# A change to a kernel

A Trainium2 kernel in raw Bass. Each change is traced through the code before it is run; then its result is given, and at the end why.

## The inputs

From the reference program:

~~~python
D_MODEL = 1024
BATCH = 1
SEQ = 1024
DEPTH = 2
GRID_W = 64
CTX_LEN = 256
ROPE_THETA = 10000.0
Q_BLOCK = 128
EPS = 1e-6
HALF_WIDTH = D_MODEL // 2
A_HEAD_DIM = 64
A_HEADS = HALF_WIDTH // A_HEAD_DIM
A_KV_HEADS = 2
A_WIDTH = A_HEADS * A_HEAD_DIM
A_KV_WIDTH = A_KV_HEADS * A_HEAD_DIM
B_HEAD_DIM = 128
B_HEADS = HALF_WIDTH // B_HEAD_DIM
B_WIDTH = B_HEADS * B_HEAD_DIM
B_CONV = 3
B_CHUNK = 128
IN_EVEN = A_WIDTH + 2 * A_KV_WIDTH + 4 * B_WIDTH + 4 * B_HEADS
MIX_EVEN = A_WIDTH + B_WIDTH
C_HEAD_DIM = 64
C_V_DIM = 2 * C_HEAD_DIM
C_HEADS = HALF_WIDTH // C_V_DIM
C_WIDTH = C_HEADS * C_V_DIM
D_HEADS = 4
D_Q_LORA = 256
D_KV_LORA = 128
D_NOPE = 64
D_ROPE = 32
D_V_DIM = HALF_WIDTH // D_HEADS
D_WIDTH = D_HEADS * D_V_DIM
IN_ODD = 3 * C_WIDTH + D_Q_LORA + D_KV_LORA + D_ROPE
MIX_ODD = C_WIDTH + D_WIDTH
N_EXPERTS = 32
N_GROUPS = 4
TOP_K = 2
D_EXPERT = 512
MOE_BLOCK = 128
kernel_name = "hybrid_gqa_mlstm_diffattn_mla_moe_prefix_dit"
~~~

The reference program's inputs, by name, type and shape:

~~~text
x: float32 [1, 1024, 1024]
c: float32 [1, 1024]
ctx: float32 [1, 256, 1024]
c_ctx: float32 [1024]
w_ada: float32 [2, 1024, 6144]
b_ada: float32 [2, 6144]
g_mix: float32 [2, 1024]
g_ffn: float32 [2, 1024]
e_w_in: float32 [1, 1024, 2832]
e_w_out: float32 [1, 1024, 1024]
e_g_q: float32 [1, 64]
e_g_k: float32 [1, 64]
e_conv_w: float32 [1, 3, 1024]
e_conv_b: float32 [1, 1024]
e_b_gates: float32 [1, 16]
e_g_h: float32 [1, 512]
o_w_in: float32 [1, 1024, 1952]
o_w_out: float32 [1, 1024, 1024]
o_g_qc: float32 [1, 64]
o_g_kc: float32 [1, 64]
o_lam: float32 [1, 4, 64]
o_g_sub: float32 [1, 128]
o_g_cq: float32 [1, 256]
o_w_uq: float32 [1, 256, 384]
o_g_ckv: float32 [1, 128]
o_w_ukv: float32 [1, 128, 768]
o_g_qd: float32 [1, 96]
o_g_kd: float32 [1, 96]
w_router: float32 [1024, 32]
b_router: float32 [32]
w1: float32 [2, 32, 1024, 512]
w3: float32 [2, 32, 1024, 512]
w2: float32 [2, 32, 512, 1024]
~~~

## The kernel

This version passes the check below. Parts that the changes do not touch are left out, as marked.

~~~python
# ... lines 1 to 3 stand in the diff
from concourse import mybir
F32 = mybir.dt.float32
I32 = mybir.dt.int32
U32 = mybir.dt.uint32
F32R = mybir.dt.float32r
ALU = mybir.AluOpType
ACT = mybir.ActivationFunctionType
AX = mybir.AxisListType
P = 128
D = 1024
KD = D // P
SEQ, CTX = 1024, 256
T = SEQ + CTX
# ... lines 17 to 22 left out
BH, BD = 4, 128
# ... lines 24 to 27 left out
DK = DN + DR
CW = CH * CV
IN_ODD = 3 * CW + DQL + DKL + DR
# ... lines 31 to 37 stand in the diff
        self.sem, self.base, self.k = nc.alloc_semaphore(name), 0, 0
    def up(self, k=1):
        self.k += k
        return self.sem, k
    def now(self):
        return self.sem, self.base + self.k
    def turn(self, i, per):
        if i is None:
            return
        self.start = self.base + self.k if not hasattr(self, "start") or self.start is None else self.start
        self.base, self.k, self.per = self.start + i * per, 0, per
    def turned(self, turns):
        assert self.k == self.per, (self.k, self.per)
        self.base, self.k, self.start = self.start + turns * self.per, 0, None
# ... lines 52 to 56 left out
    for _ in range(3):
# ... lines 58 to 72 left out
def modulation(nc, g, A, L):
    NB = 4
    NCH = 2 * 6 * D // 512
    RING, LOW_RING = 4, 2
    with nc.cleanup_on_exit():
        last = nc.alloc_sbuf_tensor("wa_last", [P, KD * 512], F32)
# ... lines 79 to 83 left out
        th = nc.alloc_sbuf_tensor("th", [P, 2 * KD], F32)
        cs = nc.alloc_sbuf_tensor("cs", [P, 2, KD], F32)
        cs4 = nc.alloc_sbuf_tensor("cs4", [P, 4, KD], F32R)
        hi = nc.alloc_sbuf_tensor("wa_hi", [P, RING, 512], F32R)
        lo = nc.alloc_sbuf_tensor("wa_lo", [P, LOW_RING, 512], F32R)
        both = nc.alloc_sbuf_tensor("mod_both", [P, 2, 4, 2], F32)
# ... lines 90 to 96 left out
        w_in = [nc.alloc_semaphore(f"w_in{b}") for b in range(NB)]
# ... lines 98 to 100 left out
        used, hi_ready, lo_ready = (nc.alloc_semaphore("mod_" + n) for n in ("used", "hi_ready", "lo_ready"))
# ... lines 102 to 130 left out
            def _(pool):
                pool.dma_start(g.x_dram[0:CTX, :], A["ctx"].rearrange("b t d -> (b t) d")).then_inc(x_copied, 16)
                pool.dma_start(g.x_dram[CTX:T, :], A["x"].rearrange("b t d -> (b t) d")).then_inc(x_copied, 16)
                pool.wait_ge(x_copied, 32)
# ... lines 135 to 244 left out
    for first, second, op, at in ((cos, sin, ALU.subtract, 0), (sin, cos, ALU.add, 1)):
# ... lines 246 to 251 left out
def walk_tiles(eng, tile, c=None, per=0):
# ... lines 253 to 265 left out
    first = isinstance(i, int) and i == 0 and h == 0
    return first, final, final and h == 1, (i, 0) if h else (i - 1, 1), (i + 1, 0) if h else (i, 1)
def modulation_of(g, layer, i, h, k):
    kind = 1 if isinstance(i, int) and i == 0 else 0
# ... lines 270 to 277 left out
        hT = nc.alloc_sbuf_tensor("hT", [P, 2, KD, P], F32)
        S = Shared()
        qk = nc.alloc_sbuf_tensor("qk", [P, QK], F32)
        S.sq = nc.alloc_sbuf_tensor("sq", [P, QK], F32)
        S.nrm = nc.alloc_sbuf_tensor("nrm", [P, QK], F32)
        qkr = S.sq
        S.ra = nc.alloc_sbuf_tensor("ra", [P, AH + AKV, AD // 2], F32)
        S.rb = nc.alloc_sbuf_tensor("rb", [P, AH + AKV, AD // 2], F32)
        vo = nc.alloc_sbuf_tensor("vo", [P, 2 * BW], F32)
        S.ss = nc.alloc_sbuf_tensor("hn_ss", [P, 16], F32)
        S.r = nc.alloc_sbuf_tensor("hn_r", [P, 16], F32)
        S.s1 = nc.alloc_sbuf_tensor("hn_s1", [P, 16], F32)
        S.s2 = nc.alloc_sbuf_tensor("hn_s2", [P, 16], F32)
# ... lines 291 to 294 left out
        def s(name):
            return nc.alloc_semaphore("ep_" + name)
        x_sq, xh_ready = s("x_sq"), s("xh_ready")
        x_in = [s("x_in0"), s("x_in1")]
        t_done, h_act, h_dve = s("t_done"), s("h_act"), s("h_dve")
# ... lines 300 to 307 left out
            def _(sp):
                for h in range(2):
                    sp.dma_start(x[:, h, :], g.x_dram[h * P:(h + 1) * P, :]).then_inc(x_in[h], 16)
                with sp.Fori(0, PAIRS - 1) as j:
                    for h in range(2):
                        sp.wait_ge(t_done, j * 4 + 2 * h + 2)
                        sp.dma_start(x[:, h, :], g.x_dram[bass.ds(j * 256 + (2 + h) * P, P), :]).then_inc(x_in[h], 16)
            @block.gpsimd
            def _(pool):
                pool.memset(zeros[:, :], 0.0).then_inc(zeroed, 1)
                pool.wait_ge(zeroed, 1)
                rows = g.y_dram.rearrange("(b p) d -> p b d", p=P)
                for half in range(2):
                    pool.dma_start(rows[:, :, half * 512:(half + 1) * 512],
                                   zeros[:, :].unsqueeze(1).to_broadcast([P, MAXB, 512])).then_inc(filled, 16)
                pool.wait_ge(filled, 32)
# ... lines 324 to 499 left out
    def s(name):
        return nc.alloc_semaphore("ml_" + name)
# ... lines 502 to 674 left out
                def own():
                    dve.wait_ge(*c.now())
# ... lines 677 to 809 left out
    def s(name):
        return nc.alloc_semaphore(tag + name)
# ... lines 812 to 816 left out
        ps_t = nc.alloc_psum_tensor(tag + "ps_t", [P, 512], F32)
# ... lines 818 to 820 left out
        mixed, t_done, t_out, o_done, o_out = s("mixed"), s("t_done"), s("t_out"), s("o_done"), s("o_out")
        def walk(eng, visit, start=None, own=None, per_job=0):
# ... lines 823 to 940 left out
                def own():
                    dve.wait_ge(*c.now())
# ... lines 943 to 994 left out
        self.turns, self.ntiles, self.scale, self.jobs, self.stage = turns, ntiles, scale, jobs, stage
# ... lines 996 to 1014 left out
        mm = pe.matmul(ps[:, k * P:(k + 1) * P], col[:, k:k + 1].to_broadcast([P, P]), g.ident, start=True, stop=True)
# ... lines 1016 to 1019 left out
    def s(name):
        return nc.alloc_semaphore(tag + name)
# ... lines 1022 to 1024 left out
    for _, kind in tiles:
        if kind not in kinds:
# ... lines 1027 to 1031 left out
        rows = nc.alloc_sbuf_tensor(tag + "rows", [P, NROW, D], F32)
# ... lines 1033 to 1047 left out
        w_in = [s(f"w_in{n}") for n in range(4)]
# ... lines 1049 to 1085 left out
                def own():
                    pool.wait_ge(*pc.now())
# ... lines 1088 to 1203 left out
                def own():
                    dve.wait_ge(*c.now())
# ... lines 1206 to 1250 left out
    M.heads, M.rows = BH, L.hb[:, :, :]
# ... lines 1252 to 1261 left out
    def s(name):
        return nc.alloc_semaphore("op_" + name)
# ... lines 1264 to 1266 left out
        hT = nc.alloc_sbuf_tensor("op_hT", [P, 2, KD, P], F32)
        qk = nc.alloc_sbuf_tensor("op_qk", [P, QK], F32)
        S = Shared()
        S.sq, S.nrm, gains = L.spare[:, 0:QK], L.spare[:, QK:2 * QK], L.spare[:, 2 * QK:3 * QK]
        gqk = gains.rearrange("p (n d) -> p n d", d=CD)
        qkr = S.sq
        S.ra = nc.alloc_sbuf_tensor("op_ra", [P, NH, CD // 2], F32)
        S.rb = nc.alloc_sbuf_tensor("op_rb", [P, NH, CD // 2], F32)
        S.ss = nc.alloc_sbuf_tensor("op_ss", [P, 16], F32)
        S.r = nc.alloc_sbuf_tensor("op_r", [P, 16], F32)
        S.s1 = nc.alloc_sbuf_tensor("op_s1", [P, 16], F32)
        S.s2 = nc.alloc_sbuf_tensor("op_s2", [P, 16], F32)
# ... lines 1279 to 1281 left out
        w_in, x_sq, xh_ready, g_in = s("w_in"), s("x_sq"), s("xh_ready"), s("g_in")
        x_in = [s("x_in0"), s("x_in1")]
        t_done, h_act, h_dve = s("t_done"), s("h_act"), s("h_dve")
# ... lines 1285 to 1289 left out
            def _(sp):
                for k in range(KD):
                    sp.dma_start(w[:, k, :], A["o_w_in"][0, k * P:(k + 1) * P, :]).then_inc(w_in, 16)
                for name, (at, width) in GO.items():
                    src = A[name].rearrange("a b d -> a (b d)") if name == "o_lam" else A[name]
                    sp.dma_start(L.go[:, at:at + width], src.partition_broadcast(P)).then_inc(g_in, 16)
                for h in range(2):
                    sp.dma_start(x[:, h, :], g.x_dram[h * P:(h + 1) * P, :]).then_inc(x_in[h], 16)
                with sp.Fori(0, PAIRS - 1) as j:
                    for h in range(2):
                        sp.wait_ge(t_done, j * 4 + 2 * h + 2)
                        sp.dma_start(x[:, h, :], g.x_dram[bass.ds(j * 256 + (2 + h) * P, P), :]).then_inc(x_in[h], 16)
# ... lines 1302 to 1445 left out
    def s(name):
        return nc.alloc_semaphore("ol_" + name)
# ... lines 1448 to 1455 left out
        S = Shared()
        S.sq, S.nrm = L.spare[:, 0:2 * NH * DK], L.spare[:, 2 * NH * DK:4 * NH * DK]
        S.ra = nc.alloc_sbuf_tensor("ol_ra", [P, NH, DR // 2], F32)
        S.rb = nc.alloc_sbuf_tensor("ol_rb", [P, NH, DR // 2], F32)
        S.ss, S.r, S.s1, S.s2 = (nc.alloc_sbuf_tensor("ol_" + n, [P, 2 * NT], F32) for n in ("ss", "r", "s1", "s2"))
        e12 = nc.alloc_sbuf_tensor("ol_e12", [P, 2], F32)
        ps_t = nc.alloc_psum_tensor("ol_ps_t", [P, 512], F32)
        ps_u = nc.alloc_psum_tensor("ol_ps_u", [P, 3, 512], F32)
        ps_x = nc.alloc_psum_tensor("ol_ps_x", [P, 2, 2, 512], F32)
        c = Count(nc, "ol_dve_step")
        w_in, lam_sum, lam_exp = s("w_in"), s("lam_sum"), s("lam_exp")
        zs_ready, t_done, t_out, u_done, u_act, u_dve = s("zs_ready"), s("t_done"), s("t_out"), s("u_done"), s("u_act"), s("u_dve")
        qk_ready, x_done, x_act, x_dve = s("qk_ready"), s("x_done"), s("x_act"), s("x_dve")
        def walk(eng, turn, c=None, per=0):
            with eng.Fori(0, PAIRS - 1) as i:
                if c:
                    c.turn(i, per)
                turn(i, False)
            if c:
                c.turned(PAIRS - 1)
            turn(PAIRS - 1, True)
        with nc.Block() as block:
            @block.sync
            def _(sp):
                sp.dma_start(wuq[:, :, :], A["o_w_uq"][0].rearrange("(k p) n -> p k n", p=P)).then_inc(w_in, 16)
                sp.dma_start(wukv[:, :], A["o_w_ukv"][0]).then_inc(w_in, 16)
# ... lines 1482 to 1546 left out
                def own():
                    dve.wait_ge(*c.now())
# ... lines 1549 to 1631 left out
def odd_mix(g, A, L):
    M = Shared()
# ... lines 1634 to 1636 left out
    M.heads, M.rows = CH, L.cat[:, :, 0:CW]
# ... lines 1638 to 1642 left out
def route(nc, g, A, layer, R, nt):
    tag = f"rt{layer}_"
    n, m = nt * NE, nt * NG
    def s(name):
        return nc.alloc_semaphore(tag + name)
    with nc.cleanup_on_exit():
        def sb(name, cols, dt=F32):
# ... lines 1650 to 1664 stand in the diff
        consts, tok_ready, assigned, counted, placed, cleared, scattered, listed = (
            s("consts"), s("tok_ready"), s("assigned"), s("counted"), s("placed"), s("cleared"), s("scattered"), s("listed"))
        def ge(ap):
            return ap[:, 0:n].rearrange("p (a e) -> p a e", e=PER)
        def te(ap):
            return ap[:, 0:n].rearrange("p (t e) -> p t e", e=NE)
        with nc.Block() as block:
            @block.gpsimd
# ... lines 1673 to 1679 stand in the diff
                pool.wait_ge(tok_ready, 1)
                pool.wait_ge(cleared, 16)
                pool.wait_ge(placed, 1)
                for k in range(2 * nt):
                    pool.indirect_dma_start(out=R.list_dram, out_offset=bass.IndirectOffsetOnAxis(slot_i[:, k:k + 1].bitcast(U32), 0),
# ... lines 1685 to 1697 stand in the diff
                pe.matmul(ps_a[:, 0:n], g.consts[:, 2 * P:3 * P], tmp[:, 0:n], start=True, stop=True)
                pe.matmul(ps_b[:, 0:n], g.ones, tmp[:, 0:n], start=True, stop=True).then_inc(counted, 1)
            @block.vector
            def _(dve):
                def own():
# ... lines 1703 to 1709 stand in the diff
                    dve.tensor_reduce(top2, src3, AX.X, ALU.max).then_inc(*c.up())
                    own()
                    dve.tensor_tensor(one3, src3, top2.unsqueeze(2).to_broadcast(wide), ALU.is_equal).then_inc(*c.up())
                    own()
                    key3 = key[:, 0:groups * count].rearrange("p (a e) -> p a e", e=count)
                    dve.tensor_tensor(key3, one3, down[:, PER - count:PER].unsqueeze(1).to_broadcast(wide), ALU.mult).then_inc(*c.up())
                    own()
                    dve.tensor_reduce(best[:, 0:groups], key3, AX.X, ALU.max).then_inc(*c.up())
                    own()
                    dve.tensor_tensor(one3, key3, best[:, 0:groups].unsqueeze(2).to_broadcast(wide), ALU.is_equal).then_inc(*c.up())
# ... lines 1720 to 1741 left out
                for k in range(2):
                    dve.tensor_tensor(R.gate[:, 0:nt, k], gs[:, k * nt:(k + 1) * nt], gs[:, 3 * nt:4 * nt], ALU.mult).then_inc(*c.up())
                dve.wait_ge(counted, 1)
                dve.tensor_tensor(key[:, 0:n], ps_a[:, 0:n], tmp[:, 0:n], ALU.subtract).then_inc(*c.up())
                dve.memset(sel[:, 0:NE], 0.0).then_inc(*c.up())
                for t in range(1, nt):
                    own()
                    dve.tensor_tensor(sel[:, t * NE:(t + 1) * NE], sel[:, (t - 1) * NE:t * NE], ps_b[:, (t - 1) * NE:t * NE], ALU.add).then_inc(*c.up())
# ... lines 1750 to 1777 stand in the diff
                    own()
                    dve.tensor_tensor(te(one), te(one), te(key), ALU.mult).then_inc(*c.up())
# ... lines 1780 to 1786 stand in the diff
                own()
# ... lines 1788 to 1942 stand in the diff
        return nc.alloc_semaphore(tag + name)
    with nc.cleanup_on_exit():
        kinds = sorted({sec[2] for sec in M.sections})
        rows = nc.alloc_sbuf_tensor(tag + "rows", [P, len(kinds), D], F32)
        x = nc.alloc_sbuf_tensor(tag + "x", [P, 4, D], F32)
        y = nc.alloc_sbuf_tensor(tag + "y", [P, 4, 2, D], F32)
        ps = nc.alloc_psum_tensor(tag + "ps", [P, 2, D], F32)
# ... lines 1950 to 1952 left out
        pairs = []
        for count, tile0, kind in M.sections:
            pairs += [(tile0 + 2 * j, kind) for j in range(count)]
        with nc.Block() as block:
            @block.sync
            def _(sp):
                for n, (tile, kind) in enumerate(pairs):
                    for h in range(2):
                        b, use = 2 * (n % 2) + h, n // 2
                        if use:
                            sp.wait_ge(x_st[b], 16 * use)
                        sp.dma_start(x[:, b, :], M.x_rows(tile + h)).then_inc(x_in[b], 16)
            @block.gpsimd
            def _(pool):
                for n, (tile, kind) in enumerate(pairs):
                    for h in range(2):
                        b = 2 * (n % 2) + h
                        if n > 1:
                            pool.wait_ge(x_new, 2 * (n - 2) + h + 1)
                        for k in range(2):
                            pool.indirect_dma_start(out=y[:, b, k, :], out_offset=None, in_=R.y_dram,
                                                    in_offset=bass.IndirectOffsetOnAxis(R.dest[:, 2 * (tile + h) + k:2 * (tile + h) + k + 1].bitcast(U32), 0)).then_inc(y_in[b], 16)
            @block.tensor
            def _(pe):
                for n, kind in enumerate(kinds):
                    broadcast_rows(pe, g, ps[:, n, :], g.mod[:, layer * 48 + V_G2 * KD:layer * 48 + V_G2 * KD + KD, kind], row_mm)
            @block.scalar
            def _(act):
                for n, (tile, kind) in enumerate(pairs):
                    for h in range(2):
                        b = 2 * (n % 2) + h
                        act.wait_ge(x_new, 2 * n + h + 1)
                        act.dma_start(R.final(tile + h), x[:, b, :]).then_inc(x_st[b], 16)
                for b in range(4):
                    act.wait_ge(x_st[b], 16 * len(pairs[b // 2::2]))
            @block.vector
            def _(dve):
                def own():
                    dve.wait_ge(*c.now())
# ... lines 1992 to 1995 left out
                for n, (tile, kind) in enumerate(pairs):
                    for h in range(2):
                        b, use = 2 * (n % 2) + h, n // 2
                        y0, y1 = y[:, b, 0, :], y[:, b, 1, :]
                        dve.wait_ge(y_in[b], 32 * (use + 1))
# ... lines 2001 to 2004 left out
                        dve.tensor_tensor(y0, y0, rows[:, kinds.index(kind), :], ALU.mult).then_inc(*c.up())
                        own()
                        dve.wait_ge(x_in[b], 16 * (use + 1))
# ... lines 2008 to 2027 stand in the diff
    g.x_dram = nc.dram_tensor("x_stream", (T, D), F32, kind="Internal").ap()
    g.consts = nc.alloc_sbuf_tensor("consts_sb", [P, NCONST], F32)
    g.ident = g.consts[:, 0:P]
    g.ones = g.consts[:, P:2 * P]
    g.cols = nc.alloc_sbuf_tensor("cols", [P, COLS_B], F32)
    g.mod = nc.alloc_sbuf_tensor("mod", [P, 96, 2], F32)
    g.gain = nc.alloc_sbuf_tensor("gain", [P, 2, 2, KD, 2], F32)
    g.rope = nc.alloc_sbuf_tensor("rope_sb", [P, NT, 96], F32)
    g.gbc = nc.alloc_sbuf_tensor("gbc", [P, GB_N], F32)
    g.broadcasts = [(n, g.gbc[:, GB[n][0]:GB[n][0] + GB[n][1]]) for n in GB]
    g.bc = {n: g.gbc[:, GB[n][0]:GB[n][0] + GB[n][1]] for n in GB}
# ... lines 2039 to 2045 stand in the diff
    with nc.cleanup_on_exit():
        L = Shared()
        L.qT = nc.alloc_sbuf_tensor("qT", [P, 4, T], F32)
        L.kT = nc.alloc_sbuf_tensor("kT", [P, T], F32)
        L.v = nc.alloc_sbuf_tensor("v", [P, NT, AKW], F32)
        L.gates = nc.alloc_sbuf_tensor("gates", [P, NT, 4 * BH], F32)
        L.zT = nc.alloc_sbuf_tensor("zT", [P, 8, T], F32)
        with nc.cleanup_on_exit():
            L.w = nc.alloc_sbuf_tensor("w", [P, KD, IN_EVEN], F32)
            L.w_in = nc.alloc_semaphore("e_w_in_loaded")
# ... lines 2056 to 2060 left out
        if only is None or 2 in only:
# ... lines 2062 to 2068 left out
        M = even_mix(g, A, L)
# ... lines 2070 to 2073 left out
    if upto in (5, 6, 7):
        return
    with nc.cleanup_on_exit():
# ... lines 2077 to 2102 left out
        M = odd_mix(g, A, L)
# ... lines 2104 to 2106 left out
    R.final = lambda t: out[0, t * P:(t + 1) * P, :]
    ffn(nc, g, A, 1, M, R, NTL, upto)
def places(vectors):
    at, out = 0, {}
# ... lines 2111 to 2122 left out
    consts = np.concatenate([np.eye(P, dtype=np.float32), np.ones((P, P), np.float32), upper, lower,
                             (upper - 1) * np.float32(BIG), (lower - 1) * np.float32(BIG)], axis=1)
# ... lines 2125 to 2133 left out
    return consts, np.concatenate(rope, axis=1).astype(np.float32)
# ... lines 2135 to 2141 left out
    consts, rope = constants()
# ... lines 2143 to 2152 left out
~~~

## The check

Each version is built for the chip and then run in the instruction-level simulator with its race detector on. The run must end, and the outputs must be finite and agree with the reference within bounds. A version can fail by a data race, a semaphore race, a deadlock, NaN or inf, wrong values, a read of memory that it has not written, or a refusal by the build. The simulator fills memory that was never written with NaN and refuses most reads of bytes that still belong to an earlier tile. The race detector takes semaphore waits and drains, with what follows from them, as order. Queue order serves between TensorE's matmuls and transposes, except in the row-tile case below; on another engine it does not order a compute instruction's write after an earlier compute instruction's read, whatever the distance. It also counts as data races, when nothing orders them, two engines on one PSUM bank and 32-partition quadrant, reads included; two matmuls from different row tiles of one tiling mode into one bank and quadrant; and two Pool instructions in which different Q7 cores both read or both write the same 16 partitions, the cores being counted from each operand's start partition. A wait on an engine's compute instruction covers its earlier compute instructions. Most reads of SBUF or PSUM bytes last written under another tensor's name are refused, padding included.

## Change 1, to the kernel above

~~~diff
--- before.py
+++ after.py
@@ -1,3 +1,4 @@
+import math
 from contextlib import ExitStack
 import numpy as np
 import concourse.bass as bass
@@ -31,7 +32,12 @@
 LAM_INIT = 0.8 - 0.6 * float(np.exp(-0.3))
 NE, NG, DE = 32, 4, 512
 PER = NE // NG
-MAXB = 2 * T // P + NE - 1
+HALF = P // 2
+NPAIR = NE // 2
+MAXB = 2 * T // HALF + NPAIR - 1
+LISTW = MAXB + 1
+RING = 16
+PER_PAIR = 12
 BIG = 1e30
 class Count:
     def __init__(self, nc, name):
@@ -1650,15 +1656,18 @@
             return nc.alloc_sbuf_tensor(tag + name, [P, cols], dt)
         sel, one1, one2, key, tmp = (sb(x, n) for x in ("sel", "one1", "one2", "key", "tmp"))
         m1, m2, top, best = (sb(x, m) for x in ("m1", "m2", "top", "best"))
-        down, number = sb("down", PER), sb("number", NE)
+        down = sb("down", PER)
         gs = sb("gs", 4 * nt)
         blocks, ends, ones_e = sb("blocks", NE), sb("ends", NE), sb("ones_e", NE)
         blk_i = sb("blk_i", NE, I32)
+        rounds, first, index = sb("rounds", NPAIR), sb("first", NPAIR), sb("index", NPAIR)
+        half = sb("half", NE)
         place, place_i, lo, hi = sb("place", 2 * nt), sb("place_i", 2 * nt, I32), sb("lo", 2 * nt, I32), sb("hi", 2 * nt, I32)
         lo_f, hi_f = sb("lo_f", 2 * nt), sb("hi_f", 2 * nt)
         slot_i = sb("slot_i", 2 * nt, I32)
+        rank_f, sixty_f = sb("rank_f", 2 * nt), sb("sixty_f", 2 * nt)
         tok = sb("tok", nt, I32)
-        zero = sb("zero", MAXB, I32)
+        zero = sb("zero", LISTW, I32)
         ps_a = nc.alloc_psum_tensor(tag + "ps_a", [P, 512], F32)
         ps_b = nc.alloc_psum_tensor(tag + "ps_b", [P, 512], F32)
         c = Count(nc, tag + "dve_step")
@@ -1673,7 +1682,9 @@
             def _(pool):
                 pool.iota(down[:, :], pattern=[[-1, PER]], base=PER, channel_multiplier=0,
                           allow_small_or_imprecise_dtypes=True).then_inc(consts, 1)
-                pool.iota(number[:, :], pattern=[[1, NE]], base=0, channel_multiplier=0,
+                pool.iota(index[:, :], pattern=[[1, NPAIR]], base=0, channel_multiplier=0,
+                          allow_small_or_imprecise_dtypes=True).then_inc(consts, 1)
+                pool.iota(half[:, :].rearrange("p (n h) -> p n h", h=2), pattern=[[0, NPAIR], [HALF, 2]], base=0, channel_multiplier=0,
                           allow_small_or_imprecise_dtypes=True).then_inc(consts, 1)
                 pool.memset(zero[:, :], 0).then_inc(consts, 1)
                 pool.iota(tok[:, :], pattern=[[P, nt]], base=0, channel_multiplier=1).then_inc(tok_ready, 1)
@@ -1685,13 +1696,15 @@
                                             in_=tok[:, k // 2:k // 2 + 1], in_offset=None).then_inc(scattered, 16)
             @block.sync
             def _(sp):
-                sp.wait_ge(consts, 3)
+                sp.wait_ge(consts, 4)
                 sp.dma_start(R.list_dram.rearrange("(p b) o -> p (b o)", p=P), zero[:, :]).then_inc(cleared, 16)
-                load_expert(sp, A, layer, R, 0, 0)
-                sp.wait_ge(scattered, 16 * 2 * nt)
-                sp.dma_start(R.list[:, :], R.list_dram.rearrange("(p b) o -> p (b o)", p=P)).then_inc(listed, 16)
-                load_expert(sp, A, layer, R, 1, 1)
-                sp.wait_ge(listed, 16)
+                for q in range(RING):
+                    load_chunk(sp, A, layer, R, 2 * (q // PER_PAIR), q // PER_PAIR, q % PER_PAIR)
+            @block.scalar
+            def _(act):
+                act.wait_ge(scattered, 16 * 2 * nt)
+                act.dma_start(R.list[:, :], R.list_dram.rearrange("(p b) o -> p (b o)", p=P)).then_inc(listed, 16)
+                act.wait_ge(listed, 16)
             @block.tensor
             def _(pe):
                 pe.wait_ge(assigned, 1)
@@ -1703,7 +1716,7 @@
                     dve.wait_ge(*c.now())
                 dve.memset(ones_e[:, :], 1.0).then_inc(*c.up())
                 dve.tensor_tensor(te(sel), R.scores[:, 0:nt, :], g.bc["b_router"].unsqueeze(1).to_broadcast([P, nt, NE]), ALU.add).then_inc(*c.up())
-                dve.wait_ge(consts, 3)
+                dve.wait_ge(consts, 4)
                 def first_of(src3, top2, one3, count, groups):
                     wide = [P, groups, count]
                     own()
@@ -1750,28 +1763,31 @@
                 own()
                 dve.tensor_tensor(blocks[:, :], sel[:, n - NE:n], ps_b[:, n - NE:n], ALU.add).then_inc(*c.up())
                 own()
-                dve.tensor_scalar(blk_i[:, :], blocks[:, :], float(P - 1), None, ALU.add).then_inc(*c.up())
-                own()
-                dve.tensor_scalar(blk_i[:, :], blk_i[:, :], 7, None, ALU.logical_shift_right).then_inc(*c.up())
-                own()
-                dve.tensor_scalar(blocks[:, :], blk_i[:, :], 1.0, None, ALU.max).then_inc(*c.up())
-                own()
-                dve.tensor_tensor_scan(ends[:, :], ones_e[:, :], blocks[:, :], 0.0, ALU.mult, ALU.add).then_inc(*c.up())
-                own()
-                dve.tensor_tensor(ends[:, :], ends[:, :], blocks[:, :], ALU.subtract).then_inc(*c.up())
-                own()
-                dve.tensor_tensor(number[:, :], ends[:, :], number[:, :], ALU.subtract).then_inc(*c.up())
-                own()
-                dve.scalar_tensor_tensor(out=number[:, :], in0=number[:, :], scalar=16.0, in1=blocks[:, :], op0=ALU.mult, op1=ALU.add).then_inc(*c.up())
-                own()
-                dve.tensor_scalar(number[:, :], number[:, :], -1.0, None, ALU.add).then_inc(*c.up())
-                own()
-                pairs = number[:, :].rearrange("p (n h) -> p n h", h=2)
-                dve.scalar_tensor_tensor(out=R.table[:, :].unsqueeze(2), in0=pairs[:, :, 1:2], scalar=512.0, in1=pairs[:, :, 0:1],
-                                         op0=ALU.mult, op1=ALU.add).then_inc(*c.up())
+                dve.tensor_scalar(blk_i[:, :], blocks[:, :], float(HALF - 1), None, ALU.add).then_inc(*c.up())
+                own()
+                dve.tensor_scalar(blk_i[:, :], blk_i[:, :], 6, None, ALU.logical_shift_right).then_inc(*c.up())
+                own()
+                dve.tensor_copy(blocks[:, :], blk_i[:, :]).then_inc(*c.up())
+                own()
+                dve.tensor_reduce(rounds[:, :], blocks[:, :].rearrange("p (n h) -> p n h", h=2), AX.X, ALU.max).then_inc(*c.up())
+                own()
+                dve.tensor_scalar(rounds[:, :], rounds[:, :], 1.0, None, ALU.max).then_inc(*c.up())
+                own()
+                dve.tensor_tensor_scan(ends[:, 0:NPAIR], ones_e[:, 0:NPAIR], rounds[:, :], 0.0, ALU.mult, ALU.add).then_inc(*c.up())
+                own()
+                dve.tensor_tensor(first[:, :], ends[:, 0:NPAIR], rounds[:, :], ALU.subtract).then_inc(*c.up())
+                own()
+                dve.tensor_tensor(index[:, :], first[:, :], index[:, :], ALU.subtract).then_inc(*c.up())
+                own()
+                dve.scalar_tensor_tensor(out=index[:, :], in0=index[:, :], scalar=32.0, in1=rounds[:, :], op0=ALU.mult, op1=ALU.add).then_inc(*c.up())
+                own()
+                dve.tensor_scalar(R.table[:, 0:NPAIR], index[:, :], -1.0, None, ALU.add).then_inc(*c.up())
+                dve.tensor_copy(R.table[:, NPAIR:NPAIR + 1], ends[:, NPAIR - 1:NPAIR]).then_inc(*c.up())
                 dve.tensor_tensor(key[:, 0:n], key[:, 0:n], sel[:, 0:n], ALU.add).then_inc(*c.up())
-                own()
-                dve.scalar_tensor_tensor(out=te(key), in0=ends[:, :].unsqueeze(1).to_broadcast([P, nt, NE]), scalar=float(P), in1=te(key),
+                dve.scalar_tensor_tensor(out=blocks[:, :].rearrange("p (n h) -> p n h", h=2), in0=first[:, :].unsqueeze(2).to_broadcast([P, NPAIR, 2]),
+                                         scalar=float(P), in1=half[:, :].rearrange("p (n h) -> p n h", h=2), op0=ALU.mult, op1=ALU.add).then_inc(*c.up())
+                own()
+                dve.scalar_tensor_tensor(out=te(key), in0=blocks[:, :].unsqueeze(1).to_broadcast([P, nt, NE]), scalar=2048.0, in1=te(key),
                                          op0=ALU.mult, op1=ALU.add).then_inc(*c.up())
                 pl = place[:, :].rearrange("p (t k) -> p t k", k=2)
                 for k, one in enumerate((one1, one2)):
@@ -1780,7 +1796,19 @@
                     own()
                     dve.tensor_reduce(pl[:, :, k], te(one), AX.X, ALU.add).then_inc(*c.up())
                 own()
-                dve.tensor_copy(R.dest[:, 0:2 * nt], place[:, :]).then_inc(*c.up())
+                dve.tensor_copy(place_i[:, :], place[:, :]).then_inc(*c.up())
+                own()
+                dve.tensor_scalar(lo[:, :], place_i[:, :], 2047, None, ALU.bitwise_and).then_inc(*c.up())
+                dve.tensor_scalar(hi[:, :], place_i[:, :], 11, None, ALU.logical_shift_right).then_inc(*c.up())
+                own()
+                dve.tensor_copy(rank_f[:, :], lo[:, :]).then_inc(*c.up())
+                dve.tensor_scalar(lo[:, :], lo[:, :], 6, None, ALU.logical_shift_right).then_inc(*c.up())
+                dve.tensor_copy(hi_f[:, :], hi[:, :]).then_inc(*c.up())
+                own()
+                dve.tensor_copy(sixty_f[:, :], lo[:, :]).then_inc(*c.up())
+                dve.tensor_tensor(rank_f[:, :], rank_f[:, :], hi_f[:, :], ALU.add).then_inc(*c.up())
+                own()
+                dve.scalar_tensor_tensor(out=R.dest[:, 0:2 * nt], in0=sixty_f[:, :], scalar=float(HALF), in1=rank_f[:, :], op0=ALU.mult, op1=ALU.add).then_inc(*c.up())
                 own()
                 dve.tensor_scalar(lo[:, :], R.dest[:, 0:2 * nt], P - 1, None, ALU.bitwise_and).then_inc(*c.up())
                 dve.tensor_scalar(hi[:, :], R.dest[:, 0:2 * nt], 7, None, ALU.logical_shift_right).then_inc(*c.up())
@@ -1788,155 +1816,199 @@
                 dve.tensor_copy(lo_f[:, :], lo[:, :]).then_inc(*c.up())
                 dve.tensor_copy(hi_f[:, :], hi[:, :]).then_inc(*c.up())
                 own()
-                dve.scalar_tensor_tensor(out=slot_i[:, :], in0=lo_f[:, :], scalar=float(MAXB), in1=hi_f[:, :], op0=ALU.mult, op1=ALU.add).then_inc(*c.up())
+                dve.scalar_tensor_tensor(out=slot_i[:, :], in0=lo_f[:, :], scalar=float(LISTW), in1=hi_f[:, :], op0=ALU.mult, op1=ALU.add).then_inc(*c.up())
                 own()
                 dve.sem_inc(placed, 1)
-def load_expert(sp, A, layer, R, e, h):
-    for dst, name in ((R.w1, "w1"), (R.w3, "w3")):
-        sp.dma_start(dst[:, h, :, :], A[name][layer, bass.ds(e, 1), :, :].rearrange("o (k p) n -> p (o k) n", p=P)).then_inc(R.w13_in[h], 16)
-    sp.dma_start(R.w2[:, h, :, :], A["w2"][layer, bass.ds(e, 1), :, :].rearrange("o (k p) n -> p (o k) n", p=P)).then_inc(R.w2_in[h], 16)
-def split_entry(nc, entry, h):
-    one = entry // 512 if h else entry % 512
-    return nc.s_assert_within(one // 16, 0, MAXB - NE, skip_runtime_bounds_check_because="MAXB blocks at most, one each for NE experts"), one % 16
+def load_chunk(sp, A, layer, R, e, u, c):
+    slot = (u * PER_PAIR + c) % RING
+    for h in range(2):
+        if c < 8:
+            f, name, kh = c // 4, ("w1", "w3")[c // 2 % 2], c % 2
+            src = A[name][layer, bass.ds(e + h, 1), kh * 512:(kh + 1) * 512, f * 256:(f + 1) * 256].rearrange("o (k p) n -> p (o k) n", p=P)
+            dst = R.w[:, slot, h, :].rearrange("p (k n) -> p k n", n=256)
+        else:
+            src = A["w2"][layer, bass.ds(e + h, 1), (c - 8) * P:(c - 7) * P, :].rearrange("o p n -> p (o n)")
+            dst = R.w[:, slot, h, :]
+        sp.dma_start(dst, src).then_inc(R.w_in[slot], 16)
 def experts(nc, g, A, layer, R):
     tag = f"ex{layer}_"
-    KE = DE // P
+    TURN = RING // math.gcd(RING, PER_PAIR)
+    USES = TURN * PER_PAIR // RING
     def s(name):
         return nc.alloc_semaphore(tag + name)
     with nc.cleanup_on_exit():
-        w1, w3, w2, w13_in, w2_in = R.w1, R.w3, R.w2, R.w13_in, R.w2_in
-        idx = nc.alloc_sbuf_tensor(tag + "idx", [P, 3], I32)
-        xg = nc.alloc_sbuf_tensor(tag + "xg", [P, 3, D], F32)
-        xT = nc.alloc_sbuf_tensor(tag + "xT", [P, 3, KD, P], F32)
-        th = nc.alloc_sbuf_tensor(tag + "th", [P, 2, P], F32)
-        hT = nc.alloc_sbuf_tensor(tag + "hT", [P, 3, KE, P], F32)
-        y = nc.alloc_sbuf_tensor(tag + "y", [P, 3, D], F32)
-        ps_x = nc.alloc_psum_tensor(tag + "ps_x", [P, 2, 512], F32)
-        ps_h = nc.alloc_psum_tensor(tag + "ps_h", [P, 4, 512], F32)
+        idx = nc.alloc_sbuf_tensor(tag + "idx", [P, 1], I32)
+        xg = nc.alloc_sbuf_tensor(tag + "xg", [P, D], F32)
+        xT = nc.alloc_sbuf_tensor(tag + "xT", [P, KD, P], F32)
+        th = nc.alloc_sbuf_tensor(tag + "th", [P, 2, 256], F32)
+        hr = nc.alloc_sbuf_tensor(tag + "hr", [P, 2, 256], F32)
+        hT = nc.alloc_sbuf_tensor(tag + "hT", [P, 4, P], F32)
+        y = nc.alloc_sbuf_tensor(tag + "y", [P, D], F32)
+        ps_h = nc.alloc_psum_tensor(tag + "ps_h", [P, 2, 2, 512], F32)
+        ps_x = nc.alloc_psum_tensor(tag + "ps_x", [P, 512], F32)
+        ps_t = nc.alloc_psum_tensor(tag + "ps_t", [P, 512], F32)
         ps_y = nc.alloc_psum_tensor(tag + "ps_y", [P, 2, 512], F32)
         w_used, written = s("w_used"), s("written")
-        idx_done, idx_seen, gathered = s("idx_done"), s("idx_seen"), [s("gathered0"), s("gathered1"), s("gathered2")]
-        t_done, x_act, x_dve, h_done, th_done, th_used, h_ready = (s("t_done"), s("x_act"), s("x_dve"), s("h_done"),
-                                                                  s("th_done"), s("th_used"), s("h_ready"))
-        y_done, y_act, y_dve, y_st = s("y_done"), s("y_act"), s("y_dve"), [s("y_st0"), s("y_st1"), s("y_st2")]
-        def walk(eng, block_of, expert_end=None):
-            with eng.Fori(0, NE // 2) as i:
-                entry = eng.value_load(R.table[0:1, bass.ds(i, 1)], min_val=0, max_val=512 * 512 - 1)
-                for h in range(2):
-                    e = i * 2 + h
-                    before, more = split_entry(nc, entry, h)
-                    first = before + e
-                    block_of(i, e, h, h, first, 2, i)
-                    with eng.If(more > 0):
-                        with eng.Fori(0, more) as b:
-                            gb = nc.s_assert_within(first + b + 1, 1, MAXB - 1, skip_runtime_bounds_check_because="the experts have MAXB blocks at most")
-                            block_of(i, e, h, 2, gb, 1, before + b)
-                    if expert_end:
-                        expert_end(i, e, h)
+        idx_done, idx_seen, gathered, x_turned, x_act, x_dve = s("idx_done"), s("idx_seen"), s("gathered"), s("x_turned"), s("x_act"), s("x_dve")
+        gate_done, up_done, th_done, th_used, h_ready, h_turned, hT_ready = (
+            s("gate_done"), s("up_done"), s("th_done"), s("th_used"), s("h_ready"), s("h_turned"), s("hT_ready"))
+        y_done, y_act, y_dve, y_st = s("y_done"), s("y_act"), s("y_dve"), s("y_st")
+        def total_rounds(eng):
+            return eng.value_load(R.table[0:1, NPAIR:NPAIR + 1], min_val=NPAIR, max_val=MAXB)
         with nc.Block() as block:
             @block.sync
             def _(sp):
-                with sp.Fori(1, NE // 2) as i:
-                    for h in range(2):
-                        sp.wait_ge(w_used, i * 2 + h + 1)
-                        load_expert(sp, A, layer, R, i * 2 + h, h)
+                def pair(i, u):
+                    for c in range(PER_PAIR):
+                        q = u * PER_PAIR + c
+                        if isinstance(i, int) and i == 0 and q < RING:
+                            continue
+                        sp.wait_ge(w_used, i * (TURN * PER_PAIR) + (q + 1 - RING))
+                        load_chunk(sp, A, layer, R, (i * TURN + u) * 2, u, c)
+                for u in range(TURN):
+                    pair(0, u)
+                with sp.Fori(1, NPAIR // TURN) as i:
+                    for u in range(TURN):
+                        pair(i, u)
             @block.gpsimd
             def _(pool):
-                def block_of(i, e, h, b3, gb, lag, use):
-                    pool.wait_ge(t_done, gb * 2 + (2 if lag == 2 else 4))
-                    pool.tensor_copy(idx[:, b3:b3 + 1], R.list[:, bass.ds(gb, 1)]).then_inc(idx_done, 1)
+                def gather(gb):
+                    pool.tensor_copy(idx[:, 0:1], R.list[:, bass.ds(gb, 1)]).then_inc(idx_done, 1)
                     pool.wait_ge(idx_done, gb + 1)
                     pool.sem_inc(idx_seen, 1)
-                    pool.indirect_dma_start(out=xg[:, b3, :], out_offset=None, in_=R.f_dram,
-                                            in_offset=bass.IndirectOffsetOnAxis(idx[:, b3:b3 + 1].bitcast(U32), 0)).then_inc(gathered[b3], 16)
-                walk(pool, block_of)
+                    pool.indirect_dma_start(out=xg[:, :], out_offset=None, in_=R.f_dram,
+                                            in_offset=bass.IndirectOffsetOnAxis(idx[:, 0:1].bitcast(U32), 0)).then_inc(gathered, 16)
+                gather(0)
+                total = total_rounds(pool)
+                with pool.Fori(0, total) as gb:
+                    pool.wait_ge(x_turned, gb * 2 + 2)
+                    gather(nc.s_assert_within(gb + 1, 1, MAXB, skip_runtime_bounds_check_because="a round more than there are, which nothing reads"))
+                pool.wait_ge(gathered, total * 16 + 16)
+                pool.sem_inc(idx_seen, 1)
             @block.tensor
             def _(pe):
-                pe.sem_inc(t_done, 4)
-                pe.sem_inc(w_used, 2)
-                def block_of(i, e, h, b3, gb, lag, use):
-                    pe.wait_ge(gathered[b3], use * 16 + 16)
+                pe.sem_inc(x_dve, 1)
+                pe.sem_inc(y_act, 1)
+                pe.sem_inc(y_dve, 1)
+                def turn_x(gb, half):
+                    if half == 0:
+                        pe.wait_ge(gathered, gb * 16 + 16)
+                        pe.wait_ge(x_dve, gb + 1)
+                    else:
+                        pe.wait_ge(x_act, gb + 1)
+                    for k in range(4):
+                        mm = pe.transpose(ps_x[:, k * P:(k + 1) * P], xg[:, (4 * half + k) * P:(4 * half + k + 1) * P], g.ident)
+                    mm.then_inc(x_turned, 1)
+                def turn_h(gb, f):
+                    pe.wait_ge(h_ready, gb * 2 + f + 1)
+                    for k in range(2):
+                        mm = pe.transpose(ps_t[:, (2 * f + k) * P:(2 * f + k + 1) * P], hr[:, f, k * P:(k + 1) * P], g.ident)
+                    mm.then_inc(h_turned, 1)
+                def round_of(i, u, gb, last):
+                    def take(c):
+                        q = u * PER_PAIR + c
+                        pe.wait_ge(R.w_in[q % RING], i * (USES * 32) + (q // RING + 1) * 32)
+                    def used(mm):
+                        if last:
+                            mm.then_inc(w_used, 1)
                     pe.wait_ge(x_act, gb + 1)
-                    pe.wait_ge(x_dve, gb + 1)
-                    for half in range(2):
-                        for k in range(4 * half, 4 * half + 4):
-                            mm = pe.transpose(ps_x[:, half, (k % 4) * P:(k % 4) * P + P], xg[:, b3, k * P:(k + 1) * P], g.ident)
-                        mm.then_inc(t_done, 1)
-                    if b3 < 2:
-                        pe.wait_ge(w13_in[h], i * 32 + 32)
-                    pe.wait_ge(x_act, gb + 2)
-                    for f in range(KE):
-                        pe.wait_ge(h_ready, gb * 4 + f + 1)
-                        for n, w in enumerate((w1, w3)):
-                            for k in range(KD):
-                                if f == 0 and n == 0 and k == 4:
-                                    pe.wait_ge(x_dve, gb + 2)
-                                mm = pe.matmul(ps_h[:, f, n * P:(n + 1) * P], w[:, h, k, f * P:(f + 1) * P], xT[:, b3, k, :],
-                                               start=k == 0, stop=k == KD - 1)
-                        mm.then_inc(h_done, 1)
-                    if b3 < 2:
-                        pe.wait_ge(w2_in[h], i * 16 + 16)
+                    for f in range(2):
+                        for w in range(2):
+                            for kh in range(2):
+                                c = f * 4 + w * 2 + kh
+                                take(c)
+                                for k4 in range(4):
+                                    k = 4 * kh + k4
+                                    if f == 0 and w == 0 and k == 4:
+                                        pe.wait_ge(x_dve, gb + 2)
+                                    for h in range(2):
+                                        rows = slice(h * HALF, (h + 1) * HALF)
+                                        mm = pe.matmul(ps_h[rows, f, w, 0:256], xT[:, k, rows], R.w[:, (u * PER_PAIR + c) % RING, h, k4 * 256:(k4 + 1) * 256],
+                                                       start=k == 0, stop=k == KD - 1)
+                                        if k4 == 0 and h == 0 and c:
+                                            used(mm)
+                            mm.then_inc((gate_done, up_done)[w], 1)
+                            if f == 1 and w == 0:
+                                turn_h(gb, 0)
+                    turn_x(gb + 1, 0)
                     pe.wait_ge(y_act, gb + 1)
                     pe.wait_ge(y_dve, gb + 1)
-                    for half in range(2):
-                        for k in range(KE):
-                            if half == 0:
-                                pe.wait_ge(h_ready, gb * 4 + 5 + k)
-                            mm = pe.matmul(ps_y[:, half, :], hT[:, b3, k, :], w2[:, h, k, half * 512:(half + 1) * 512],
-                                           start=k == 0, stop=k == KE - 1)
-                        mm.then_inc(y_done, 1)
-                def expert_end(i, e, h):
-                    pe.matmul(ps_h[:, 0, 0:P], g.ident, g.ident, start=True, stop=True).then_inc(w_used, 1)
-                walk(pe, block_of, expert_end)
+                    for k in range(4):
+                        take(8 + k)
+                        if k == 0:
+                            pe.wait_ge(hT_ready, gb * 2 + 1)
+                        if k == 2:
+                            pe.wait_ge(hT_ready, gb * 2 + 2)
+                        for half in range(2):
+                            for h in range(2):
+                                rows = slice(h * HALF, (h + 1) * HALF)
+                                mm = pe.matmul(ps_y[rows, half, :], hT[:, k, rows], R.w[:, (u * PER_PAIR + 8 + k) % RING, h, half * 512:(half + 1) * 512],
+                                               start=k == 0, stop=k == 3)
+                                if half == 0 and h == 0:
+                                    used(mm)
+                            if k == 3:
+                                mm.then_inc(y_done, 1)
+                        if k == 0:
+                            turn_h(gb, 1)
+                        if k == 1:
+                            turn_x(gb + 1, 1)
+                    if last:
+                        pe.matmul(ps_x[0:1, 0:1], g.ident[:, 0:1], g.ident[:, 0:1], start=True, stop=True).then_inc(w_used, 1)
+                turn_x(0, 0)
+                turn_x(0, 1)
+                with pe.Fori(0, NPAIR // TURN) as i:
+                    for u in range(TURN):
+                        entry = pe.value_load(R.table[0:1, bass.ds(i * TURN + u, 1)], min_val=0, max_val=32 * 64 - 1)
+                        before = nc.s_assert_within(entry // 32, 0, MAXB - NPAIR, skip_runtime_bounds_check_because="MAXB rounds at most, one each for the pairs")
+                        more = entry % 32
+                        start = before + (i * TURN + u)
+                        with pe.If(more > 0):
+                            with pe.Fori(0, more) as b:
+                                round_of(i, u, nc.s_assert_within(start + b, 0, MAXB - 1, skip_runtime_bounds_check_because="MAXB rounds at most"), False)
+                        round_of(i, u, nc.s_assert_within(start + more, 0, MAXB - 1, skip_runtime_bounds_check_because="MAXB rounds at most"), True)
             @block.scalar
             def _(act):
-                act.sem_inc(x_act, 1)
-                act.sem_inc(y_act, 1)
-                def block_of(i, e, h, b3, gb, lag, use):
-                    act.wait_ge(t_done, gb * 2 + 5)
-                    act.wait_ge(y_done, gb * 2 + (2 if lag == 2 else 4))
-                    act.copy(xT[:, b3, 0:4, :], ps_x[:, 0, :].rearrange("p (k t) -> p k t", t=P)).then_inc(x_act, 1)
-                    for f in range(KE):
-                        act.wait_ge(h_done, gb * 4 + f + 1)
-                        act.wait_ge(th_used, gb * 4 + f + 1)
-                        act.activation(th[:, f % 2, :], ps_h[:, f, 0:P], ACT.Tanh, scale=0.5).then_inc(th_done, 1)
-                    act.wait_ge(y_done, gb * 2 + 5)
-                    act.wait_ge(y_st[b3], use * 16 + 16)
-                    act.copy(y[:, b3, 0:512], ps_y[:, 0, :]).then_inc(y_act, 1)
+                act.sem_inc(th_used, 2)
+                act.sem_inc(y_st, 16)
+                def copy_x(gb):
+                    act.wait_ge(x_turned, gb * 2 + 1)
+                    act.copy(xT[:, 0:4, :], ps_x[:, :].rearrange("p (k t) -> p k t", t=P)).then_inc(x_act, 1)
+                copy_x(0)
+                total = total_rounds(act)
+                with act.Fori(0, total) as gb:
+                    for f in range(2):
+                        act.wait_ge(gate_done, gb * 2 + f + 1)
+                        act.wait_ge(th_used, gb * 2 + f + 1)
+                        act.activation(th[:, f, :], ps_h[:, f, 0, 0:256], ACT.Tanh, scale=0.5).then_inc(th_done, 1)
+                    copy_x(gb + 1)
+                    act.wait_ge(y_done, gb * 2 + 1)
+                    act.wait_ge(y_st, gb * 16 + 16)
+                    act.copy(y[:, 0:512], ps_y[:, 0, :]).then_inc(y_act, 1)
                     act.wait_ge(y_act, gb + 2)
                     act.wait_ge(y_dve, gb + 2)
-                    act.dma_start(R.y_dram[bass.ds(gb * P, P), :], y[:, b3, :]).then_inc(y_st[b3], 16)
-                for b in range(3):
-                    act.sem_inc(y_st[b], 16)
-                walk(act, block_of)
-                entry = act.value_load(R.table[0:1, NE // 2 - 1:NE // 2], min_val=0, max_val=512 * 512 - 1)
-                before, more = split_entry(nc, entry, 1)
-                for b in range(2):
-                    act.wait_ge(y_st[b], 16 + 16 * (NE // 2))
-                act.wait_ge(y_st[2], (before + more) * 16 + 16)
+                    act.dma_start(R.y_dram[bass.ds(gb * P, P), :], y[:, :]).then_inc(y_st, 16)
+                act.wait_ge(y_st, total * 16 + 16)
                 act.sem_inc(written, 1)
             @block.vector
             def _(dve):
-                dve.sem_inc(x_dve, 1)
-                dve.sem_inc(y_dve, 1)
-                dve.sem_inc(th_used, 2)
-                dve.sem_inc(h_ready, 4)
-                dve.sem_inc(y_done, 4)
-                def block_of(i, e, h, b3, gb, lag, use):
-                    dve.wait_ge(t_done, gb * 2 + 6)
-                    dve.wait_ge(y_done, gb * 2 + (2 if lag == 2 else 4))
-                    dve.tensor_copy(xT[:, b3, 4:8, :], ps_x[:, 1, :].rearrange("p (k t) -> p k t", t=P)).then_inc(x_dve, 1)
-                    for f in range(KE):
-                        dve.wait_ge(th_done, gb * 4 + f + 1)
-                        dve.scalar_tensor_tensor(out=hT[:, b3, f, :], in0=th[:, f % 2, :], scalar=1.0, in1=ps_h[:, f, 0:P],
-                                                 op0=ALU.add, op1=ALU.mult).then_inc(th_used, 1)
-                        dve.wait_ge(th_used, gb * 4 + f + 3)
-                        dve.scalar_tensor_tensor(out=hT[:, b3, f, :], in0=hT[:, b3, f, :], scalar=0.5, in1=ps_h[:, f, P:2 * P],
-                                                 op0=ALU.mult, op1=ALU.mult).then_inc(h_ready, 1)
-                    dve.wait_ge(y_done, gb * 2 + 6)
-                    dve.wait_ge(y_st[b3], use * 16 + 16)
-                    dve.tensor_copy(y[:, b3, 512:1024], ps_y[:, 1, :]).then_inc(y_dve, 1)
-                walk(dve, block_of)
+                def copy_x(gb):
+                    dve.wait_ge(x_turned, gb * 2 + 2)
+                    dve.tensor_copy(xT[:, 4:8, :], ps_x[:, :].rearrange("p (k t) -> p k t", t=P)).then_inc(x_dve, 1)
+                copy_x(0)
+                total = total_rounds(dve)
+                with dve.Fori(0, total) as gb:
+                    for f in range(2):
+                        dve.wait_ge(th_done, gb * 2 + f + 1)
+                        dve.scalar_tensor_tensor(out=hr[:, f, :], in0=th[:, f, :], scalar=1.0, in1=ps_h[:, f, 0, 0:256], op0=ALU.add, op1=ALU.mult).then_inc(th_used, 1)
+                        dve.wait_ge(th_used, gb * 2 + f + 3)
+                        dve.wait_ge(up_done, gb * 2 + f + 1)
+                        dve.scalar_tensor_tensor(out=hr[:, f, :], in0=hr[:, f, :], scalar=0.5, in1=ps_h[:, f, 1, 0:256], op0=ALU.mult, op1=ALU.mult).then_inc(h_ready, 1)
+                        dve.wait_ge(h_turned, gb * 2 + f + 1)
+                        dve.tensor_copy(hT[:, 2 * f:2 * f + 2, :], ps_t[:, f * 256:(f + 1) * 256].rearrange("p (k t) -> p k t", t=P)).then_inc(hT_ready, 1)
+                    copy_x(gb + 1)
+                    dve.wait_ge(y_done, gb * 2 + 2)
+                    dve.wait_ge(y_st, gb * 16 + 16)
+                    dve.tensor_copy(y[:, 512:1024], ps_y[:, 1, :]).then_inc(y_dve, 1)
 def combine(nc, g, A, layer, M, R):
     tag = f"cb{layer}_"
     def s(name):
@@ -2008,20 +2080,19 @@
                         dve.tensor_tensor(x[:, b, :], x[:, b, :], y0, ALU.add).then_inc(x_new, 1)
 def ffn(nc, g, A, layer, M, R, nt, upto):
     with nc.cleanup_on_exit():
-        R.list = nc.alloc_sbuf_tensor(f"list{layer}", [P, MAXB], I32)
-        R.table = nc.alloc_sbuf_tensor(f"table{layer}", [P, NE // 2], I32)
         R.dest = nc.alloc_sbuf_tensor(f"dest{layer}", [P, 2 * NT], I32)
         R.gate = nc.alloc_sbuf_tensor(f"gate{layer}", [P, NT, 2], F32)
-        R.w1 = nc.alloc_sbuf_tensor(f"w1_{layer}", [P, 2, KD, DE], F32)
-        R.w3 = nc.alloc_sbuf_tensor(f"w3_{layer}", [P, 2, KD, DE], F32)
-        R.w2 = nc.alloc_sbuf_tensor(f"w2_{layer}", [P, 2, DE // P, D], F32)
-        R.w13_in, R.w2_in = ([nc.alloc_semaphore(f"{n}_in{h}_{layer}") for h in range(2)] for n in ("w13", "w2"))
-        route(nc, g, A, layer, R, nt)
-        if upto == 5:
-            return
-        experts(nc, g, A, layer, R)
-        if upto == 6:
-            return
+        with nc.cleanup_on_exit():
+            R.list = nc.alloc_sbuf_tensor(f"list{layer}", [P, LISTW], I32)
+            R.table = nc.alloc_sbuf_tensor(f"table{layer}", [P, NPAIR + 1], I32)
+            R.w = nc.alloc_sbuf_tensor(f"w_ring{layer}", [P, RING, 2, 1024], F32)
+            R.w_in = [nc.alloc_semaphore(f"w_in{q}_{layer}") for q in range(RING)]
+            route(nc, g, A, layer, R, nt)
+            if upto == 5:
+                return
+            experts(nc, g, A, layer, R)
+            if upto == 6:
+                return
         combine(nc, g, A, layer, M, R)
 def build(nc, A, out, upto=99, only=None):
     g = Shared()
@@ -2039,7 +2110,7 @@
     g.vo_dram = nc.dram_tensor("vo_dram", (T, 2 * BW), F32, kind="Internal").ap()
     R = Shared()
     R.f_dram = nc.dram_tensor("f_dram", (T, D), F32, kind="Internal").ap()
-    R.list_dram = nc.dram_tensor("list_dram", (P * MAXB, 1), I32, kind="Internal").ap()
+    R.list_dram = nc.dram_tensor("list_dram", (P * LISTW, 1), I32, kind="Internal").ap()
     g.y_dram = R.y_dram = nc.dram_tensor("y_dram", (P * MAXB, D), F32, kind="Internal").ap()
     R.final = lambda t: g.x_dram[t * P:(t + 1) * P, :]
     R.scores = nc.alloc_sbuf_tensor("scores", [P, NT, NE], F32)
~~~

### Trace

1. Hunks in order.
   - Constants: HALF=64, NPAIR=16, MAXB=2·1280/64+15=55, LISTW=56, a module RING=16, PER_PAIR=12.
   - `route` scratch: `number` goes; `rounds`, `first`, `index`, `half`, `rank_f`, `sixty_f` come; `zero` becomes 56 wide.
   - Pool constants: one more iota, so `consts` reaches 4.
   - Sync: list clear, then 16 `load_chunk` calls; the list reload moves to Activation.
   - Vector: table arithmetic on pairs; `R.dest` decoded from a packed key.
   - `experts`: rewritten with a 16-slot ring `R.w`, single buffers, PSUM `ps_h` (4 banks), `ps_x` (1), `ps_t` (1), `ps_y` (2), and new semaphores.
   - `ffn` and `build`: ring and list in an inner scope, list DRAM of P·LISTW.

2. Constants and table ranges. `consts` gets increments from three iotas and one memset: 4, matching both `wait_ge(consts, 4)`. A top-2 choice gives an expert at most 1280 tokens, so rounds ≤ 20 and rounds−1 fits `entry % 32`. `first - index` is at most 39, which is MAXB−NPAIR. The entry stays below 2048.

3. Is the packed key exact in fp32? The largest first round is 54, so `blocks` is at most 54·128+64=6976, and 6976·2048+2047 is 14,288,895, below 2^24. Decoding: `rank_f` = rank+base, and `R.dest` = base+rank+64·(rank>>6) = base+128s+r. That is round s, half offset, row r. The range is 55·128 rows of `y_dram`, so it closes arithmetically.

4. Vector reuse in the table part. `tensor_copy(blocks, blk_i)` overwrites `blocks` after an `own()` that covers its reader. The later write to `blocks` through `first` and `half` follows several `own()` calls after the `rounds` reduce. The two `R.table` writes name disjoint columns. No conflict there.

5. The decode lines need the same test:
   `dve.tensor_copy(rank_f[:, :], lo[:, :]).then_inc(*c.up())`
   `dve.tensor_scalar(lo[:, :], lo[:, :], 6, None, ALU.logical_shift_right).then_inc(*c.up())`
   The first reads all 2·nt columns of `lo`; the second writes the same columns in place. Is there a wait between them? The preceding `own()` covers the instruction that made `lo`, not the copy, and the next `own()` comes after `hi_f`. Nothing orders the write after the read of the copy. The check states that queue order outside TensorE does not order a write after an earlier read. The two are adjacent, so this is an unordered read-write pair on `lo` on every run.

6. List traffic. Pool scatters after `cleared`, `placed` and `tok_ready`; Activation waits `scattered` for 16·2·nt, loads `R.list`, and waits `listed`. The extra column 55 serves the gather beyond the last round (`gb + 1` up to 55). It was zeroed, so token 0 is fetched. Legal.

7. Ring. Pair 0 fills slots 0..11; chunks 12..15 belong to pair 1 (`q // PER_PAIR` = 1, expert 2). TURN=16/4=4, USES=3. For i=0, q=16 the loader waits `w_used` ≥ 1. The tensor engine signals on the first matmul of chunks 1..11, whose completion covers the previous chunk's matmuls, and once more at the end: 12 per pair. The `w_in` wait for q=16 is 64 on slot 0, since two 16-increments make one use. The reload waits for the slot's release, so increments of two uses do not mix. This closes.

8. Half-tile matmuls. `ps_h[rows, f, w, 0:256]` starts at partition 0 or 64, with a 64-column stationary slice and K=128. Different column tiles write disjoint quadrants, and both use all rows, so no row-tile clash arises. `start` clears the bank only on its own quadrants. Each `f`,`w` has its own bank; the total is 4+1+1+2=8.

9. Round trip 0. `turn_x(0,0)` waits `gathered` 16 and `x_dve` 1 (the tensor engine's own seed). Activation copies and raises `x_act` to 1; `turn_x(0,1)` follows; Vector copies and raises `x_dve` to 2. Round 0 waits `x_act` 1 and, at k=4, `x_dve` 2. Gate, up, `turn_h(0,0)` and `turn_x(1,0)` proceed. The output loop waits `hT_ready` 1 and 2; Vector reaches each after `h_turned` 1 and 2, with `turn_h(0,1)` issued at k=0 before the wait for 2. No cycle appears.

10. `ps_t`: `turn_h(gb, 1)` waits `h_ready` gb·2+2, which Vector raises after its copy of the first half, so the bank is free. `ps_h` for the next round follows `hT_ready` gb·2+2, after all Vector reads.

11. What of the end of a pair? The code is
   `pe.matmul(ps_x[0:1, 0:1], g.ident[:, 0:1], g.ident[:, 0:1], start=True, stop=True).then_inc(w_used, 1)`.
   For gb=0 as the last round of pair 0, at k=1 `turn_x(1, 1)` fills `ps_x` and raises `x_turned` to 4. Vector's `copy_x(1)` waits for 4 and reads the whole of `ps_x`. Between that transpose and the small matmul the tensor engine waits only on `w_in` and, at k=2, `hT_ready` 2. Vector raises `hT_ready` 2 before `copy_x(1)`, so it proves nothing about that copy. No `x_dve` 3 wait precedes the matmul; that wait first comes later, in the next round.

12. Consequence of step 11: a tensor write to `ps_x` partition 0 is unordered against a Vector read of the same bank, quadrant and bytes. If the matmul lands first, element [0,0] becomes 1.0 and spoils `xT[0, 4, 0]`. The Trainium skill's PSUM page says two engines on one bank and quadrant at once collide, at any address in it. This occurs once per pair, 16 times per layer.

13. Space. The ring is 128 KiB against 96 KiB for the old weights; expert buffers fall from about 43 KiB to about 18 KiB. The allocations that persist are partly left out, so the total cannot be formed. Operand legality shows nothing illegal: Pool touches only SBUF and DRAM, and the fp32 PSUM writes are 4-byte.

14. Forecast. The build shows no refusal and the semaphore counts show no hang. Two unordered pairs remain. The `lo` read against its in-place overwrite comes first, in `route`; the `ps_x` matmul against Vector's copy follows in `experts`. Both lack a wait on every schedule, and wrong values could only follow from the second. A data race is the expected first failure.

Verdict before the run: it fails with a data race (chance of passing: 4 in 100).

### Result

The version failed with a data race.

~~~text
PsumBankConflict: PSUM bank conflict (core 0): DVE READ(ex0_ps_x) and the earlier PE WRITE(ex0_ps_x) both use PSUM bank 4, partitions 0-31, and nothing orders them: the earlier instruction is PE instruction #4258 and engine DVE is only synchronized with PE instructions through #4249.
Prior Instruction I-9729 :  PE Matmult out=[dt.float32@ex0_ps_x_set:[[512, 1], [1, 1]]] in=[dt.float32@consts_sb_set:[[768, 128], [1, 1]], dt.float32@consts_sb_set:[[768, 128], [1, 1]]] start_tensor_calc=True stop_tensor_calc=True tile_size=(128, 32) tile_position=(0, 0)  update:S[ex0_w_used]++1
Current Instruction I-10752 : DVE TensorCopy wait:S[ex0_x_turned]>=R[DVE_tmp_10749] out=[dt.float32@ex0_xT_set+512:[[1024, 128], [1, 512]]] in=[dt.float32@ex0_ps_x_set:[[512, 128], [1, 512]]]  update:S[ex0_x_dve]++1
~~~

## Trying a fix

Step 11 found it: PE #4258 is the release matmul raising `ex0_w_used`, and DVE I-10752 is `copy_x` reading `ex0_ps_x`, synchronized only through #4249. `ps_t` is already free after `hT_ready` `gb * 2 + 2`. Step 5's `lo` overwrite gets an `own()` too.

~~~diff
--- before.py
+++ after.py
@@ -1803,4 +1803,5 @@
                 own()
                 dve.tensor_copy(rank_f[:, :], lo[:, :]).then_inc(*c.up())
+                own()
                 dve.tensor_scalar(lo[:, :], lo[:, :], 6, None, ALU.logical_shift_right).then_inc(*c.up())
                 dve.tensor_copy(hi_f[:, :], hi[:, :]).then_inc(*c.up())
@@ -1954,5 +1955,5 @@
                             turn_x(gb + 1, 1)
                     if last:
-                        pe.matmul(ps_x[0:1, 0:1], g.ident[:, 0:1], g.ident[:, 0:1], start=True, stop=True).then_inc(w_used, 1)
+                        pe.matmul(ps_t[0:1, 0:1], g.ident[:, 0:1], g.ident[:, 0:1], start=True, stop=True).then_inc(w_used, 1)
                 turn_x(0, 0)
                 turn_x(0, 1)
~~~

The release matmul now follows PE's wait at `k == 2`, which covers every Vector read of `ps_t` in that round; the next `turn_h` overwrites the element before its copy is signalled. `w_used` stays at 12 per pair. The extra `own()` waits only on earlier Vector steps, so it cannot deadlock. No space is added. The remaining risk is a later fault in the ring or the half-tile arithmetic that the first stop hid. Chance of passing: 85 in 100.

The patched version passed the check.

The run confirms the patched version under the check; it was not run on a chip. Moving the write to `ps_t` cures the `ps_x` fault with no wait added and no part of the change given up. `ps_h` would serve as well, since the same `hT_ready` wait covers its last reads. The added `own()` makes the overwrite of `lo` wait for the copy that reads it; the failing run did not report the pair, so its need is not proven.

## Why change 1 failed

The deciding rule, from the check, is that two engines on one PSUM bank and quadrant need an order. Before the change the release matmul wrote `ps_h`, whose readers the `h_ready` waits already covered.

A chip would be harmed if the accesses overlap: the PSUM page gives `PSUM_COLLISION` and wrong data. A write landing before the read would put 1.0 into `xT[0, 4, 0]`.

The trace in hindsight. The forecast of a data race was right, but the trace expected the other pair to be reported first; steps 11 and 12 hold the reported one.

Step 14, "comes first", is right in program order, since `route` is called before `experts`, but false as a forecast of the report: the message names `ex0_ps_x`. Step 5 correctly finds no `own()` between its two instructions, and the check's stated rule about a write after a read would seem to object. The failing run did not report the pair, and why is not printed.

Step 14, "wrong values could only follow from the second", is false on step 5's own premise: an overwrite of `lo` ahead of the copy would make `rank_f`, and so `R.dest`, wrong.

The patched version's pass settles the ring, list, table and half-tile doubts for the check alone. Step 13 could not form the space total from the printed lines; that the failing version was built and reached the simulator already showed that the buffers fit.

To carry over. When a dummy matmul is issued only to signal a semaphore, check that its PSUM target has no pending reader and no unordered access by another engine: find the wait, earlier on the tensor engine, that covers, directly or through other waits, the last read or write of that bank and quadrant by another engine.
